# A change to a kernel

A Trainium2 kernel in Tile. Each change is traced through the code before it is run; then its result is given, and at the end why.

## The inputs

From the reference program:

~~~python
D_MODEL = 1024
BATCH = 1
SEQ = 512
DEPTH = 1
N_BRANCH = 4
MIX = D_MODEL // 4
ML_HEADS = 4
ML_DH = MIX // ML_HEADS
ML_CHUNK = 64
GLA_HEADS = 4
GLA_DH = MIX // GLA_HEADS
GLA_RANK = 16
GLA_TAU = 16.0
GLA_CHUNK = 16
CONF_WIDTH = 31
SC_WIDTH = 3
FFN_WIDTH = 3
FFN_HIDDEN = ((8 * D_MODEL // 3 + 255) // 256) * 256
EPS = 1e-6
IN_SPLITS = (
    ("ml_q", MIX), ("ml_k", MIX), ("ml_v", MIX), ("ml_o", MIX),
    ("ml_i", ML_HEADS), ("ml_f", ML_HEADS),
    ("gla_q", MIX), ("gla_k", MIX), ("gla_v", MIX), ("gla_r", MIX), ("gla_a", GLA_RANK),
    ("conf", 2 * MIX),
    ("sc", 3 * MIX),
    ("gate", N_BRANCH * D_MODEL),
)
IN_WIDTH = sum(w for _, w in IN_SPLITS)
POOL_WIDTH = D_MODEL // 2
POOL_GROUPS = 4
POOL_GROUP_DIM = POOL_WIDTH // POOL_GROUPS
POOL_WINDOWS = (2, 4, 8, 16)
N_HEADS = 8
HEAD_DIM = 64
ATTN_WIDTH = N_HEADS * HEAD_DIM
ROT_DIM = HEAD_DIM // 4
ROPE_THETA = 500000.0
IDX_HEADS = 8
IDX_DIM = 64
TOPK_MAX = 256
Q_BLOCK = 128
def setup_inputs(seed=0):
    out = dict(first_inputs(seed))
    for name, value in second_inputs(seed + 1).items():
        if name != "x":
            out[name + "_2"] = value
    return out
def setup_inputs(seed=0):
    import zlib
    import numpy as np
    out = dict(_drawn_inputs(seed))
    spreads = {}
    factors = {'tm_post_g': 3.066,
     'cm_post_g': 3.112,
     'ml_i_bias': 64.0,
     'ml_norm_g': 7.443,
     'gla_a_bias': 6.866,
     'gla_norm_g': 6.089,
     'conf_dw_b': 8.0,
     'conf_ln_g': 6.412,
     'conf_ln_b': 34.152,
     'conf_out_b': 25.09,
     'merge_gate_b': 8.0,
     'conv_b_2': 4.422,
     'norm_mix_g_2': 2.955,
     'norm_ffn_g_2': 3.384}
    for name, (base, spread) in spreads.items():
        noise = np.random.default_rng([zlib.crc32(name.encode()), seed]).standard_normal(out[name].shape)
        drawn = base * np.exp(spread * noise) if base else spread * noise
        out[name] = __import__('jax').numpy.asarray(drawn.astype(out[name].dtype))
    for name, factor in factors.items():
        out[name] = (out[name] * factor).astype(out[name].dtype)
    return out
~~~

## The kernel

This version passes the check below. Parts that the changes do not touch are left out, as marked.

~~~python
from contextlib import ExitStack
import numpy as np
import concourse.bass as bass
import concourse.tile as tile
from concourse import mybir
from concourse._compat import with_exitstack
F32 = mybir.dt.float32
F32R = mybir.dt.float32r
I32 = mybir.dt.int32
AF = mybir.ActivationFunctionType
ALU = mybir.AluOpType
AX = mybir.AxisListType
PSUM = bass.MemoryType.PSUM
S = 512
D = 1024
KT = D // 128
FF = 2816
KF = FF // 128
EPS = 1e-6
AHEAD = 400
HALVES = ((0, 256), (256, 512))
NEG = -1.0e30
FILL = -3.0e38
MARK = -3.4e38
VECS = [
    ("tm_pre_g", 8), ("tm_post_g", 8), ("cm_pre_g", 8), ("cm_post_g", 8), ("ada_b", 48), ("c", 8),
    ("if_bias", 1), ("ml_norm_g", 2), ("gla_a_bias", 2), ("gla_norm_g", 2),
    ("conf_dw_w", 62), ("conf_dw_b", 2), ("conf_ln_g", 2), ("conf_ln_b", 2), ("conf_out_b", 8),
    ("sc_dw_w", 6), ("merge_gate_b", 32), ("ffn_dw_w", 132),
    ("norm_mix_g_2", 8), ("pool_scale_2", 4), ("norm_ffn_g_2", 8), ("conv_w_2", 132), ("conv_b_2", 44),
]
VOFF = {}
_o = 0
for _n, _w in VECS:
    VOFF[_n] = _o
    _o += _w
VTOT = _o
VSTART = 88
MT1 = ["gq0", "gq1", "gk0", "gk1", "ifa", "ca0", "cg0", "ca1", "cg1", "gv0", "gv1",
       "mq0", "mq1", "mk0", "mk1", "mv0", "mv1", "gr0", "gr1", "mo0", "mo1",
       "sb0", "sc0", "sx0", "sb1", "sc1", "sx1"]
NST = 8
PP, P_Q, P_K, PV0, PV1, PG = 4, 3, 3, 8, 10, (0,0,0,0,0,12,12,12)
NF = 4
ADA_PE = (1,)
WSTEP = (1, 1, 1, 1, 1, 1, 1, 1)
XSTEP = (2, 2, 2, 2, 0, 0, 0, 0)
MT2 = ["ik", "iq0", "iq1", "iq2", "iq3", "p0", "p1", "p2", "p3", "v0", "v1", "v2", "v3",
       "q0", "q1", "q2", "q3", "k0", "k1", "k2", "k3"]
@with_exitstack
def block_kernel(ctx, tc, io, dbg=None):
    nc = tc.nc
    V, A, G, T = nc.vector, nc.scalar, nc.gpsimd, nc.tensor
    const = ctx.enter_context(tc.tile_pool(name="const", bufs=1))
    sm = ctx.enter_context(tc.tile_pool(name="sm", bufs=3))
    wr = ctx.enter_context(tc.tile_pool(name="wr", bufs=3))
    wh = ctx.enter_context(tc.tile_pool(name="wh", bufs=3))
    wl = ctx.enter_context(tc.tile_pool(name="wl", bufs=3))
    hp = ctx.enter_context(tc.tile_pool(name="hp", bufs=1))
    yp = ctx.enter_context(tc.tile_pool(name="yp", bufs=1))
    xp = ctx.enter_context(tc.tile_pool(name="xp", bufs=1))
    ps = ctx.enter_context(tc.tile_pool(name="ps", bufs=1, space=PSUM))
    PSB = {"acc": 3, "pa": 1, "pb": 1, "pc": 1, "tp": 2}
    def bank(tag):
        return ps.tile([128, 512], F32, tag=tag, name=tag, bufs=PSB[tag])
    vec = const.tile([128, VTOT], F32, name="vec")
    cst = const.tile([128, 129], F32, name="cst")
    ones = cst[:, 128:129]
    mod = const.tile([128, 48], F32, name="mod")
    gcols = const.tile([128, 4, 8], F32, name="gcols")
    G.memset(ones, 1.0)
    ident = cst[:, 0:128]
    def vcol(name, j):
        o = VOFF[name] + j
        return vec[:, o:o + 1]
    def vcols(name, n, j=0):
        o = VOFF[name] + j
        return vec[:, o:o + n]
    hmg, htap = vcols("merge_gate_b", 32), vcols("conf_dw_w", 62)
    hln_g, hln_b, hml_g, hgla_g = (vcols(n, 2) for n in ("conf_ln_g", "conf_ln_b", "ml_norm_g", "gla_norm_g"))
    def load_consts():
        nc.sync.dma_start(out=vec[:, VSTART:], in_=io["vec"][:, VSTART:])
        for t in (hmg, htap, hln_g, hln_b, hml_g, hgla_g):
            V.tensor_scalar(t, t, 0.5, None, op0=ALU.mult)
    def dump(name, ap):
        if dbg is not None and name in dbg:
            nc.sync.dma_start(out=dbg[name], in_=ap)
    floor = [0]
    def wraw(src, n=1024):
        raw = wr.tile([128, 1024], F32, tag="raw", name="raw")
        if src is not None:
            nc.sync.dma_start(out=raw[:, :n], in_=src)
        return raw[:, :n]
    def split(hi, lo, src):
        A.activation(hi, src, AF.Copy)
        V.tensor_sub(lo, src, hi.bitcast(F32))
    def wload(src, n=1024):
        with tc.high_priority(offset=max(1, min(AHEAD, tc.cur_priority - floor[0]))):
            raw = wraw(src, n)
            hi = wh.tile([128, 1024], F32R, tag="hi", name="hi")[:, :n]
            lo = wl.tile([128, 1024], F32R, tag="lo", name="lo")[:, :n]
            split(hi, lo, raw)
        return hi, lo
    def mm3(out, wh_, wl_, ah, al, start, stop):
        T.matmul(out, wh_, ah, start=start, stop=False)
        T.matmul(out, wh_, al, start=False, stop=False)
        T.matmul(out, wl_, ah, start=False, stop=stop)
    def gemm_w(acc, w, act, t0, t1, k0=0, k1=KT, last=KT):
        for k in range(k0, k1):
            sl = slice((k - k0) * 128, (k - k0 + 1) * 128)
            mm3(acc, w[0][:, sl], w[1][:, sl], act[0][:, k, t0:t1], act[1][:, k, t0:t1], k == 0, k == last - 1)
    def gemm(src, act):
        acc = bank("acc")
        gemm_w(acc, wload(src), act, 0, 512)
        return acc
    def gemm_t(srcs, act, out):
        kn = KT // len(srcs)
        n = 1024 // kn
        for i, src in enumerate(srcs):
            w = [t.rearrange("p (k n) -> p k n", n=n) for t in wload(src)]
            for b in range(4):
                t = slice(b * 128, (b + 1) * 128)
                for k in range(kn):
                    q = i * kn + k
                    ah, al = act[0][:, q, t], act[1][:, q, t]
                    for m, (a, x_) in enumerate(((ah, w[0]), (ah, w[1]), (al, w[0]))):
                        T.matmul(out[b], a, x_[:, k], start=(q == 0 and m == 0 and b * n % 512 == 0),
                                 stop=(q == KT - 1 and m == 2), skip_group_check=True)
    def hold(w, src):
        with tc.high_priority(offset=AHEAD):
            split(w[0], w[1], wraw(src))
        return w
    class Group:
        def __init__(self, srcs, slots, accs):
            n0 = len(srcs) - len(slots)
            self.accs = accs
            self.w = [wload(s) for s in srcs[:n0]]
            self.todo = list(zip(slots, srcs[n0:]))
            self.done = [[0, 0] for _ in srcs]
        def mm(self, m, k, half, act):
            t0, t1 = HALVES[half]
            sl = slice(k * 128, (k + 1) * 128)
            wh_, wl_ = self.w[m][0][:, sl], self.w[m][1][:, sl]
            a, ah, al = self.accs[m][:, t0:t1], act[0][:, k, t0:t1], act[1][:, k, t0:t1]
            for n, (w_, x_) in enumerate(((wh_, ah), (wh_, al), (wl_, ah))):
                T.matmul(a, w_, x_, start=(k == 0 and n == 0 and half == 0), stop=(k == KT - 1 and n == 2 and half == 1),
                         skip_group_check=True)
        def step(self, k, half, act, nlast=3):
            if self.todo:
                w, src = self.todo.pop(0)
                split(w[0], w[1], wraw(src))
                self.w.append(w)
            if half == 1 and KT - nlast <= k < KT - 1:
                return
            for m in range(len(self.w)):
                for q in range(self.done[m][half], k + 1):
                    self.mm(m, q, half, act)
                self.done[m][half] = k + 1
    def rsqrt(src, scale, n):
        s = sm.tile([128, 16], F32, tag="rs_s", name="rs_s")[:, :n]
        i = sm.tile([128, 16], I32, tag="rs_i", name="rs_i")[:, :n]
        y = sm.tile([128, 16], F32, tag="rs_y", name="rs_y")[:, :n]
        u = sm.tile([128, 16], F32, tag="rs_u", name="rs_u")[:, :n]
        V.tensor_scalar(s, src, scale, EPS, op0=ALU.mult, op1=ALU.add)
        V.tensor_scalar(i, s.bitcast(I32), 1, None, op0=ALU.logical_shift_right)
        V.tensor_scalar(y.bitcast(I32), i, -1, 0x5F3759DF, op0=ALU.mult, op1=ALU.add)
        if n <= 2:
            m = sm.tile([128, 2], F32, tag="rs_m", name="rs_m")[:, :n]
            V.tensor_scalar(m, src, -0.5 * scale, -0.5 * EPS, op0=ALU.mult, op1=ALU.add)
            for _ in range(3):
                for c in range(n):
                    yc, uc = y[:, c:c + 1], u[:, c:c + 1]
                    V.scalar_tensor_tensor(uc, yc, m[:, c:c + 1], yc, op0=ALU.mult, op1=ALU.mult)
                    V.scalar_tensor_tensor(yc, uc, 1.5, yc, op0=ALU.add, op1=ALU.mult)
            return y
        for _ in range(3):
            V.tensor_tensor(u, y, y, op=ALU.mult)
            V.scalar_tensor_tensor(u, u, -0.5, s, op0=ALU.mult, op1=ALU.mult)
            V.scalar_tensor_tensor(y, u, 1.5, y, op0=ALU.add, op1=ALU.mult)
        return y
    def colsum(out, parts, nb=4):
        for b in range(nb):
            for n, p in enumerate(parts):
                T.matmul(out[:, b:b + 1], p[:, b * 128:(b + 1) * 128], ones[:, 0:1], start=(n == 0),
                         stop=(n == len(parts) - 1))
    def rowcast(y, nb=4, rb=None):
        rb = bank("tp") if rb is None else rb
        for b in range(nb):
            T.transpose(rb[:, b * 128:(b + 1) * 128], y[:, b:b + 1].to_broadcast([128, 128]), ident)
        return rb
    def rowscale(parts, scale):
        pc = bank("tp")
        colsum(pc, parts)
        return rowcast(rsqrt(pc[:, 0:4], scale, 4))
    def accumulate(dst, x, tmp, first, **kw):
        A.activation(dst if first else tmp, x, AF.Square, **kw)
        if not first:
            V.tensor_tensor(dst, dst, tmp, op=ALU.add)
    def new_h():
        return (hp.tile([128, KT, 512], F32R, tag="hh", name="hh"),
                hp.tile([128, KT, 512], F32R, tag="hl", name="hl"))
    cb = const.tile([128, D], F32, name="cb")
    def ada(i):
        raw = wraw(io["ada"][i])
        V.scalar_tensor_tensor(raw, raw, 1.0, cb, op0=ALU.mult, op1=ALU.mult, accum_out=mod[:, i:i + 1])
        V.tensor_tensor(mod[:, i:i + 1], mod[:, i:i + 1], vcol("ada_b", i), op=ALU.add)
    def pre_gain(n, j, name):
        c = (8, 32)[n] + j
        V.scalar_tensor_tensor(gcols[:, 2 * n, j:j + 1], mod[:, c:c + 1], 1.0, vcol(name, j),
                               op0=ALU.add, op1=ALU.mult)
    def post_gain(n, j, name):
        c = (16, 40)[n] + j
        V.tensor_tensor(gcols[:, 2 * n + 1, j:j + 1], mod[:, c:c + 1], vcol(name, j), op=ALU.mult)
    class Post:
        def __init__(self, tmp, sums, x, y, gain):
            self.tmp, self.sums, self.x, self.y, self.gain = tmp, sums, x, y, gain
        def add(self, m, acc, t0=0, t1=512):
            n = t1 - t0
            s = [q[:, t0:t1] for q in self.sums]
            z, x, g = self.y[:, m, t0:t1], self.x[:, m, t0:t1], self.gain[:, m:m + 1]
            if m == 0:
                A.activation(s[0], acc, AF.Square)
# ... lines 223 to 236 left out
        def rows(self, t0, t1):
# ... lines 238 to 242 left out
            u = sm.tile([128, 4], F32, tag="pu", name="pu")[:, :nb]
# ... lines 244 to 254 left out
    s0 = const.tile([128, 4], F32, name="s0")
    half1 = ExitStack()
    sp4 = half1.enter_context(tc.tile_pool(name="sp4", bufs=4))
    def m4(name, dtype=F32):
        return sp4.tile([128, 1084], dtype, tag="m4", name=name)
    stage = ExitStack()
    qkp = stage.enter_context(tc.tile_pool(name="qkp", bufs=1))
    e3 = qkp.tile([128, 4, 2, 512], F32, tag="x3", name="e3")
    gq, gk = e3[:, 0], e3[:, 1]
    with tc.tile_pool(name="st", bufs=1) as st:
        def sraw(src):
            raw = st.tile([128, 1024], F32, tag="sraw", name="sraw", bufs=4)
            nc.sync.dma_start(out=raw, in_=src)
            return raw
        def ada_st(i):
            raw = sraw(io["ada"][i])
            V.scalar_tensor_tensor(raw, raw, 1.0, cb, op0=ALU.mult, op1=ALU.mult, accum_out=mod[:, i:i + 1])
        x0 = xp.tile([128, KT, 512], F32, tag="x", name="x0")
# ... lines 273 to 276 left out
        ccol = sm.tile([128, KT], F32, tag="ccol", name="ccol", bufs=1)
        A.activation(ccol, vcols("c", 8), AF.Silu)
        scb1 = sm.tile([128, KT], F32, tag="scb1", name="scb1", bufs=1)
        V.tensor_scalar(scb1, vcols("ada_b", 8, 8), 1.0, None, op0=ALU.add)
        wstf = [st.tile([128, NF, 1024], F32R, name=f"wst{n}") for n in range(2)]
        wst = [(wstf[0][:, m], wstf[1][:, m]) for m in range(NF)]
        wst += [(m4(f"whi{m}", F32R)[:, 0:1024], m4(f"wlo{m}", F32R)[:, 0:1024]) for m in range(NF, NST - 3)]
        accs = [bank(t) for t in ("acc", "acc", "acc", "pa", "pb", "pc", "tp")]
        done = [0] * NST
        ready = 0
        def steps(ms, act, j):
            for m in ms:
                for k in range(done[m], j + 1):
                    sl = slice(k * 128, (k + 1) * 128)
                    mm3(accs[m], wst[m][0][:, sl], wst[m][1][:, sl], act[0][:, k], act[1][:, k], k == 0, k == KT - 1)
                done[m] = j + 1
        ssx = st.tile([128, 512], F32, name="ssx")
        def xload(j):
            nc.sync.dma_start(out=x0[:, j], in_=io["xT"][:, j])
            sq = ssx if j == 0 else st.tile([128, 512], F32, tag="sq", name="sq", bufs=2)
            A.activation(sq, x0[:, j], AF.Square)
            if j:
                V.tensor_tensor(ssx, ssx, sq, op=ALU.add)
        nx = 0
        rx = None
        for j in range(KT):
# ... lines 303 to 318 left out
            if j not in (KT - 3, KT - 2):
                steps(range(min(ready, NF)), xg, j)
            if nx == KT and rx is None:
                pc = bank("tp")
                colsum(pc, [ssx])
# ... lines 324 to 326 left out
        for j in range(2):
            V.scalar_tensor_tensor(gq[:, j], accs[j], 0.125, rx, op0=ALU.mult, op1=ALU.mult)
        for j in range(2):
            V.tensor_tensor(gk[:, j], accs[2 + j], rx, op=ALU.mult)
        accs += [bank("acc") for _ in range(NST - 7)]
        load_consts()
        shp = bank("tp")
        for j in range(KT):
# ... lines 335 to 343 left out
            t = st.tile([128, 512], F32, tag="nt", name="nt", bufs=2)
# ... lines 345 to 349 left out
        shs = sm.tile([128, KT, 2], F32R, tag="sh", name="sh", bufs=1)
# ... lines 351 to 356 left out
        shr = st.tile([128, 512], F32, tag="nt", name="shr", bufs=2)[0:2]
# ... lines 358 to 361 left out
        shw = sm.tile([128, NF], F32, tag="shw", name="shw", bufs=1)
        V.tensor_reduce(shw, tp[:, 0:2 * NF].rearrange("p (m n) -> p m n", n=2), axis=AX.X, op=ALU.add)
        dump("h1", h[0].bitcast(F32))
    pend = dict(zip(MT1[NF:NST], accs[NF:]))
    floor[0] = tc.cur_priority
    with tc.tile_pool(name="p1", bufs=1) as p1:
        def t2(tag="tmp", bufs=3):
            return p1.tile([128, 512], F32, tag=tag, name=tag, bufs=bufs)
        def bo():
            return (p1.tile([128, 2, 512], F32R, tag="boh", name="boh", bufs=3),
                    p1.tile([128, 2, 512], F32R, tag="bol", name="bol", bufs=3))
        def acc_of(name):
            if name in pend:
                return pend.pop(name)
            return gemm(io["w1"][MT1.index(name)], h)
        def tok256(name):
            m = MT1.index(name + "0")
            out = [bank("acc").rearrange("p (b n) -> p b n", b=2) for _ in range(2)]
            gemm_t([io["w1"][m], io["w1"][m + 1]], h, [out[b // 2][:, b % 2] for b in range(4)])
            return out
        ifa = acc_of("ifa")
        rows = p1.tile([128, 4, 512], F32, tag="rows", name="rows")
# ... lines 384 to 398 left out
        e4 = p1.tile([128, 4, 2, 512], F32, tag="x4", name="e4")
        mq, mk, gv, go = (e4[:, n] for n in range(4))
        V.tensor_scalar(shw[:, 0:2], shw[:, 0:2], 0.125, None, op0=ALU.mult)
        u0 = m4("u0").rearrange("p (a b) -> p a b", a=2)
        G.memset(u0[:, :, 0:30], 0.0)
        cv = m4("cv")[:, 0:1024].rearrange("p (a b) -> p a b", a=2)
        for j in range(2):
            a = acc_of(f"ca{j}")
# ... lines 407 to 412 left out
        cx = p1.tile([128, 514], F32, name="cx")
        wa2 = p1.tile([128, 256], F32, name="wa2")
        nc.sync.dma_start(out=wa2[64:80], in_=io["gla_w_a2"])
        x1 = yp.tile([128, 4096], F32, tag="y", name="x1a")
        x2 = xp.tile([128, 4096], F32, tag="x", name="x2a")
# ... lines 418 to 431 left out
        fcol = p1.tile([128, 2, 16], F32, name="fcol")
# ... lines 433 to 462 left out
        def tokens(dst, src):
            tp = bank("tp")
            for b in range(4):
                T.transpose(tp[:, b * 128:(b + 1) * 128], src[:, b * 128:(b + 1) * 128], ident)
            A.activation(dst, tp.rearrange("p (b c) -> p b c", b=4) if dst.shape[1] == 4 else tp, AF.Copy)
# ... lines 468 to 474 left out
        for p in range(2):
# ... lines 476 to 500 left out
            for hh in range(2):
                r = slice(64 * hh, 64 * hh + 64)
                atp = bank(("pa", "pb")[hh])
                for b in range(4):
                    t = slice(b * 128, (b + 1) * 128)
                    T.matmul(atp[:, t], gk[r, p, t], gq[r, p, t])
                at = atz[hh]
                V.copy_predicated(at.rearrange("p b t -> p (b t)"), msk.bitcast(I32), atp)
                ats.append(at)
            o = bank("tp").rearrange("p (b c) -> p b c", b=4)
            for b in range(4):
                for hh in range(2):
                    T.matmul(o[:, b, hh * 64:hh * 64 + 64], ats[hh][:, b], gv[:, b, p * 128 + hh * 64:p * 128 + hh * 64 + 64],
                             start=(b == 0 and hh == 0), stop=False, skip_group_check=True)
                for c in range(4):
                    if b == 0 and c == 0:
                        continue
                    T.matmul(o[32 * c:32 * c + 32, b], gq[:, p, b * 128 + 32 * c:b * 128 + 32 * c + 32], sd[:, 4 * b + c],
                             start=False, stop=(b == 3 and c == 3), skip_group_check=True)
            sq = t2()
            A.activation(sq, o.rearrange("p b c -> p (b c)"), AF.Square)
            ss = sm.tile([128, 16], F32, tag="ss", name="ss")
# ... lines 523 to 534 left out
        mi = p1.tile([4, 4], F32, name="mi")
# ... lines 536 to 544 left out
        gs = p1.tile([4, 3], F32, name="gs")
# ... lines 546 to 562 left out
        dcol = p1.tile([128, 56], F32, name="dcol")
        A.activation(dcol[:, 0:40], tp[:, 0:40], AF.Copy)
        A.activation(dcol[:, 40:56], tp[:, 40:56], AF.Exp, scale=-1.0)
        mvt = m4("mv")[:, 0:1040]
        mv = mvt.rearrange("p (b h v) -> p b h v", b=4, h=4)
        G.memset(mv[:, :, :, 64:65], 1.0)
        for n, o in enumerate(tok256("mv")):
            A.activation(mv[:, 2 * n:2 * n + 2, :, 0:64], o.rearrange("p b (h v) -> p b h v", h=4), AF.Copy)
        num = m4("num")[:, 0:1040].rearrange("p (b h v) -> p b h v", b=4, h=4)
        joff = [0, 512, 896, 1152]
        for hd in range(4):
# ... lines 574 to 598 left out
        rd = sm.tile([128, 16], F32, tag="rd", name="rd")
# ... lines 600 to 605 left out
        ss = sm.tile([128, 16], F32, tag="ss", name="ss")
# ... lines 607 to 658 left out
        def conf_conv():
            for j in range(2):
                V.tensor_scalar(cv[:, j], u0[:, j, 0:512], htap[:, j:j + 1], vcol("conf_dw_b", j),
                                op0=ALU.mult, op1=ALU.add)
                for k in range(1, 31):
                    V.scalar_tensor_tensor(cv[:, j], u0[:, j, k:k + 512], htap[:, 2 * k + j:2 * k + j + 1], cv[:, j],
                                           op0=ALU.mult, op1=ALU.add)
# ... lines 666 to 687 left out
        ones256 = p1.tile([128, 128], F32, name="ones256")
        G.memset(ones256, 1.0 / 256.0)
        conf_conv()
        mrg = yp.tile([128, KT, 512], F32, tag="y", name="mrg")
# ... lines 692 to 694 left out
        for bi, b in enumerate(order):
            if bi == 3:
                mh = (p1.tile([128, KT, 512], F32R, tag="x4", name="mhh"),
                      qkp.tile([128, KT, 512], F32R, tag="x3", name="mhl"))
            yw = None
            for m in range(KT):
                if bi == 2 and m == 4:
                    br[2] = conf_norm()
                gt = gemm(io["wg"][b * KT + m], h)
# ... lines 704 to 731 left out
        x = xp.tile([128, KT, 512], F32, tag="x", name="x")
        for j in range(KT):
            nc.sync.dma_start(out=x[:, j], in_=io["xT"][:, j])
        y = yp.tile([128, KT, 512], F32, tag="y", name="y1")
        post = Post(t2, [t2("th", 3) for _ in range(3)], x, y, gcols[:, 1])
        NA = 4
# ... lines 738 to 740 left out
        for m in range(KT - NA, KT):
            if m == KT - NA:
                a = p1.tile([128, 2, 1024], F32R, tag="rows", name="hw")
# ... lines 744 to 757 left out
    def btmp():
        nbt[0] += 1
        return cb[:, nbt[0] % 4 * 256:nbt[0] % 4 * 256 + 256]
    def advance(x, y, r1, j, t0, t1):
        t = btmp()
        V.tensor_tensor(t, y[:, j, t0:t1], r1, op=ALU.mult)
        V.tensor_tensor(x[:, j, t0:t1], x[:, j, t0:t1], t, op=ALU.add)
    def normed(x, j, g, rb, sh, h, t0, t1):
        t = btmp()
        hi, lo = h[0][:, j, t0:t1], h[1][:, j, t0:t1]
        V.scalar_tensor_tensor(t, x[:, j, t0:t1], g, rb, op0=ALU.mult, op1=ALU.mult)
        if sh is None:
            split(hi, lo, t)
        else:
            A.activation(hi, t, AF.Identity, bias=sh)
            V.scalar_tensor_tensor(lo, t, sh, hi.bitcast(F32), op0=ALU.add, op1=ALU.subtract)
    ACC6 = ("acc", "acc", "acc", "pa", "pb", "pc")
    class Act:
        def __init__(self, make):
            self.make, self.tiles = make, {}
        def tile(self, n):
            if n not in self.tiles:
                self.tiles[n] = self.make(n)
            return self.tiles[n]
        def __getitem__(self, i):
            p, k, *t = i
            return self.tile(k // 2)[(p, k % 2, *t)]
    def ffn_act(pool, shared=()):
        def make(name):
            def f(n):
                if n in shared:
                    return m4(f"{name}{n}", F32R)[:, 0:1024].rearrange("p (k t) -> p k t", k=2)
                return pool.tile([128, 2, 512], F32R, name=f"{name}{n}")
            return f
        act = Act(make("act_h")), Act(make("act_l"))
        for a in act:
            for n in range(KF // 2):
                if n not in shared:
                    a.tile(n)
        return act
    def late(act, n):
        return [tuple(a.tile(m).rearrange("p k t -> p (k t)") for a in act) for m in range(8, 8 - n, -1)]
    def ffn_up(pool_t, up, act, h, first, taps, bias):
        for m in range(KF):
            e = []
            for s in range(2):
                i = s * KF + m
                acc = first[2 * m + s] if 2 * m + s < len(first) else gemm(up[2 * m + s], h)
                t = pool_t()
                if bias is None:
                    A.activation(t, acc, AF.Copy, scale=vcol(taps, 88 + i))
                else:
                    A.activation(t, acc, AF.Identity, scale=vcol(taps, 88 + i), bias=vcol(bias, i))
                V.scalar_tensor_tensor(t[:, 1:512], acc[:, 0:511], vcol(taps, 44 + i), t[:, 1:512],
                                       op0=ALU.mult, op1=ALU.add)
                V.scalar_tensor_tensor(t[:, 2:512], acc[:, 0:510], vcol(taps, i), t[:, 2:512],
                                       op0=ALU.mult, op1=ALU.add)
                e.append(t)
            A.activation(e[0], e[0], AF.Silu)
            V.tensor_tensor(e[0], e[0], e[1], op=ALU.mult)
            split(act[0][:, m], act[1][:, m], e[0])
    kcut = [(0, 8), (8, 16), (16, 22)]
    with tc.tile_pool(name="f1", bufs=1) as f1:
        def fe():
            return f1.tile([128, 512], F32, tag="ffe", name="ffe", bufs=5)
        act = ffn_act(f1, (9, 10))
        first = [bank(t) for t in ACC6]
        grp = Group([io["up1"][m] for m in range(6)], [(m4("g1h", F32R)[:, 0:1024], m4("g1l", F32R)[:, 0:1024]) for _ in range(2)] + late(act, 1), first)
        h = new_h()
        for n, (t0, t1) in enumerate(HALVES):
            for j in range(KT):
                advance(x, y, rbs[n][0], j, t0, t1)
                normed(x, j, gcols[:, 2, j:j + 1], rbs[n][1], mod[:, 24 + j:25 + j], h, t0, t1)
                grp.step(j, n, h)
        dump("x1", x)
        ffn_up(fe, io["up1"], act, h, first, "ffn_dw_w", None)
        y = yp.tile([128, KT, 512], F32, tag="y", name="y2")
        sums = [fe() for _ in range(3)]
        post = Post(fe, sums, x, y, gcols[:, 3])
        NB = 2
        def down(m, acc, t0, t1):
            for a, b in kcut:
                w = wload(io["dn1"][m][:, a * 128:b * 128], (b - a) * 128)
                gemm_w(acc, w, act, t0, t1, a, b, KF)
        for m in range(KT - NB):
            acc = bank("acc")
            down(m, acc, 0, 512)
            post.add(m, acc)
        rbs = []
        for t0, t1 in HALVES:
            for m in range(KT - NB, KT):
                acc = bank("acc")[:, 0:t1 - t0]
                down(m, acc, t0, t1)
                post.add(m, acc, t0, t1)
            rbs.append(post.rows(t0, t1))
        dump("y2", y)
    half1.close()
    with tc.tile_pool(name="p2", bufs=1) as p2:
        def t2(tag="tmp", bufs=4):
            return p2.tile([128, 512], F32, tag=tag, name=tag, bufs=bufs)
        cs = p2.tile([128, 2, 512], F32, tag="cs", name="cs")
        cos, sin = cs[:, 0], cs[:, 1]
        rc = p2.tile([128, 16], F32, name="rc")
        nc.sync.dma_start(out=cos, in_=io["cos"])
        nc.sync.dma_start(out=sin, in_=io["sin"])
        nc.sync.dma_start(out=rc, in_=io["rc"])
        sth = p2.tile([128, 4, 1024], F32R, tag="e1", name="sth")
        stl = p2.tile([128, 4, 1024], F32R, tag="e2", name="stl")
        first2 = [bank(t) for t in ACC6]
        grp = Group([io["w2"][m] for m in range(6)], [(sth[:, m], stl[:, m]) for m in range(3)], first2)
        h = new_h()
        for n, (t0, t1) in enumerate(HALVES):
            for j in range(KT):
                advance(x, y, rbs[n][0], j, t0, t1)
                normed(x, j, vcol("norm_mix_g_2", j), rbs[n][1], None, h, t0, t1)
                grp.step(j, n, h)
        dump("x2", x)
        e2 = p2.tile([128, 8, 512], F32, tag="e2", name="e2")
        vs = e2[:, 0:4]
        swap = list(range(8, 16)) + list(range(8)) + list(range(16, 32))
        def proj(name):
            m = MT2.index(name)
            return first2[m] if m < 6 else gemm(io["w2"][m], h)
        def rope(x, n=128):
            w = t2()
            V.stream_shuffle(w[:n], x, swap)
            V.tensor_tensor(x, x, cos[:n], op=ALU.mult)
            V.tensor_tensor(w[:n], w[:n], sin[:n], op=ALU.mult)
            V.tensor_tensor(x, x, w[:n], op=ALU.add)
        def stack(dst, x, e):
            r, r2 = slice(64 * e, 64 * e + 64), slice(64 - 64 * e, 128 - 64 * e)
            A.activation(dst[r], x[r], AF.Copy)
            V.tensor_sub(dst[r2], x[r], dst[r].bitcast(F32))
        ik = t2()
        iw = p2.tile([128, 512], F32, tag="iw", name="iw")
        acc = proj("ik")
        A.activation(iw[64:72], acc[64:72], AF.Copy)
        A.activation(ik[0:64], acc[0:64], AF.Copy)
        rope(ik[0:64], 64)
        ikk = p2.tile([128, 2, 512], F32R, tag="qa", name="ikk")
        for e in range(2):
            r = slice(64 * e, 64 * e + 64)
            A.activation(ikk[r, 0], ik[0:64], AF.Copy)
            V.tensor_sub(ikk[r, 1], ik[0:64], ikk[0:64, 0].bitcast(F32))
        tp = bank("tp")
        for b in range(1, 4):
            T.transpose(tp[:, 8 * b:8 * b + 8], iw[64:72, b * 128:(b + 1) * 128], ident[64:72, 64:72])
        wq = p2.tile([128, 32], F32, name="wq")
        A.activation(wq[:, 8:32], tp[:, 8:32], AF.Copy, scale=8.0 ** -0.5)
        iq = p2.tile([128, 8, 512], F32R, tag="e1", name="iq")
        for j in range(4):
            t = t2()
            A.activation(t, proj(f"iq{j}"), AF.Copy)
            rope(t)
            stack(iq[:, 2 * j], t, 0)
            stack(iq[:, 2 * j + 1], t, 1)
        moff = [0, 128, 384, 768]
        mb = p2.tile([128, 1280], F32, name="mb")
        G.memset(mb[:, 0:128], 0.0)
        G.affine_select(mb[:, 0:128], mb[:, 0:128], pattern=[[-1, 128]], base=0, channel_multiplier=1,
                        compare_op=ALU.is_ge, fill=NEG)
        bg = []
        def pump(n):
            for _ in range(min(n, len(bg))):
                bg.pop(0)()
        def topk_round(wk):
            m8 = sm.tile([128, 8], F32, tag="m8", name="m8")
            V.max(m8, wk)
            V.match_replace(wk, m8, wk, MARK)
        def score(b, hd):
            n = (b + 1) * 128
            wk = mb[:, moff[b]:moff[b] + n]
            r = slice(64 * (hd % 2), 64 * (hd % 2) + 64)
            t = slice(b * 128, (b + 1) * 128)
            sp = bank(("pa", "pb")[hd % 2])
            T.matmul(sp[:, :n], iq[:, hd, t], ikk[:, 0, :n], start=True, stop=False)
# ... lines 934 to 949 left out
        pw = p2.tile([128, 4, 128], F32, tag="iw", name="pw")
        nc.sync.dma_start(out=pw, in_=io["pw"])
        ub = p2.tile([128, 2, 528], F32, tag="ub", name="ub")
        G.memset(ub[:, :, 0:16], 0.0)
        mixl = p2.tile([128, 4, 512], F32R, tag="mixl", name="mixl")
        mixh = []
        def pool_w(g, d):
            pp = bank("tp")
            T.matmul(pp, pw[:, g], d)
            if g == 0:
                mixh.append(p2.tile([128, 4, 512], F32R, tag="iq", name="mixh"))
            A.activation(mixh[0][:, g], pp, AF.Copy, scale=vcol("pool_scale_2", g))
            V.scalar_tensor_tensor(mixl[:, g], pp, vcol("pool_scale_2", g), mixh[0][:, g].bitcast(F32),
                                   op0=ALU.mult, op1=ALU.subtract)
        todo = []
        for g in range(4):
            acc = proj(f"p{g}")
            if len(todo) > 1:
                todo.pop(0)()
            u = t2()
            A.activation(u, acc, AF.Copy)
# ... lines 971 to 983 left out
            V.scalar_tensor_tensor(sm_[:, w - 1:], sm_[:, w - 1:], 1.0 / w, u[:, w - 1:], op0=ALU.mult, op1=ALU.subtract)
            todo.append(lambda g=g, d=sm_: pool_w(g, d))
            pump(PP)
        vb = [bank(t) for t in ("acc", "acc", "pc", "tp")]
        m = MT2.index("v0")
        pump(PV0)
        gemm_t([io["w2"][m + n] for n in range(4)], h, vb)
        for b in range(4):
            A.activation(vs[:, b], vb[b], AF.Copy)
        for f in todo:
            f()
        pump(PV1)
        e1 = p2.tile([128, 2, 4, 512], F32, tag="e1", name="e1")
# ... lines 997 to 1003 left out
        mrg = yp.tile([128, KT, 512], F32, tag="y", name="mrg2")
        def gate(i):
            gt = gemm(io["wg2"][i], h)
            th = t2("th", 2)
            A.activation(th, gt, AF.Tanh, scale=0.5)
            return th
        def out4(src, m, w, b):
            if m % 2 == 0:
                w[0] = wload(src[m // 2])
            y = bank("acc")
            for k in range(4):
                o = ((m % 2) * 4 + k) * 128
                mm3(y, w[0][0][:, o:o + 128], w[0][1][:, o:o + 128], b[0][:, k], b[1][:, k], k == 0, k == 3)
            return y
        oh = p2.tile([128, 4, 512], F32R, tag="oh", name="oh")
        ol = p2.tile([128, 4, 512], F32R, tag="ol", name="ol")
        ob = {}
        def pair(j):
            if j % 2:
                qa = p2.tile([128, 2, 512], F32R, tag="qa", name="qa1")
                kl = p2.tile([128, 512], F32R, tag="iw", name="kl1")
            else:
                qa = p2.tile([128, 2, 528], F32R, tag="ub", name="qa0")
                kl = p2.tile([128, 512], F32R, tag="ik", name="kl0")
# ... lines 1028 to 1037 left out
        def head(b, j, e):
# ... lines 1039 to 1047 left out
            mn = sm.tile([128, 1], F32, tag="mn", name="mn")
            sm1 = sm.tile([128, 1], F32, tag="sm1", name="sm1")
            V.tensor_tensor_reduce(out=z, in0=sp[:, :n], in1=mb[:, moff[b]:moff[b] + n], op0=ALU.add, op1=ALU.min,
                                   scale=-0.125, scalar=3.0e38, accum_out=mn)
            A.activation(z, z, AF.Exp, scale=-1.0, bias=mn, accum_out=sm1)
            V.reciprocal(sm1, sm1)
            V.tensor_scalar(z, z, sm1, None, op0=ALU.mult)
            tp = bank("tp")
            for i in range(b + 1):
                T.transpose(tp[:, i * 128:(i + 1) * 128], z[:, i * 128:(i + 1) * 128], ident)
            pT = e2[:, 6 + e]
            A.activation(pT[:, :n], tp[:, :n], AF.Copy)
            for i in range(b + 1):
                T.matmul(o[r, t], vs[:, i, j * 128 + 64 * e:j * 128 + 64 * e + 64], pT[:, i * 128:(i + 1) * 128],
                         start=(i == 0), stop=(i == b))
            if b == 3 and e == 1:
                A.activation(oh[:, j], o, AF.Copy)
                V.tensor_sub(ol[:, j], o, oh[:, j].bitcast(F32))
        for j in range(4):
            bg.append(lambda j=j: pair(j))
            bg += [lambda b=b, j=j, e=e: head(b, j, e) for b in range(4) for e in range(2)]
        w = [None]
        for m in range(KT):
            th = gate(m)
            y = out4(io["wpp"], m, w, (mixh[0], mixl))
            V.scalar_tensor_tensor(mrg[:, m], th, 1.0, y, op0=ALU.add, op1=ALU.mult)
            pump(PG[m])
        pump(len(bg))
        dump("oh", oh.bitcast(F32))
        mh = (p2.tile([128, KT, 512], F32R, tag="e1", name="mh2"), p2.tile([128, KT, 512], F32R, tag="e2", name="ml2"))
        for m in range(KT):
            th = gate(KT + m)
            y = out4(io["wap"], m, w, (oh, ol))
            V.scalar_tensor_tensor(th, th, 1.0, y, op0=ALU.add, op1=ALU.mult)
            V.tensor_tensor(mrg[:, m], mrg[:, m], th, op=ALU.add)
            A.activation(mh[0][:, m], mrg[:, m], AF.Copy, scale=0.5)
            V.scalar_tensor_tensor(mh[1][:, m], mrg[:, m], 0.5, mh[0][:, m].bitcast(F32),
                                   op0=ALU.mult, op1=ALU.subtract)
        sx = p2.tile([128, 512], F32, tag="iw", name="sx")
        NC = 4
        def xadd(m, acc, t0, t1):
            xs = x[:, m, t0:t1]
            V.tensor_tensor(xs, xs, acc, op=ALU.add)
            sq = t2()[:, 0:t1 - t0]
            A.activation(sx if m == 0 else sq, xs, AF.Square)
            if m:
                V.tensor_tensor(sx[:, t0:t1], sx[:, t0:t1], sq, op=ALU.add)
        for m in range(KT - NC):
            xadd(m, gemm(io["wo2"][m], mh), 0, 512)
        hw = [p2.tile([128, 2, 1024], F32R, tag=t, name="hw" + t) for t in ("oh", "ol", "iq", "mixl")]
        held = [hold((hw[0][:, i], hw[1][:, i]) if i < 2 else (hw[2][:, i - 2], hw[3][:, i - 2]), io["wo2"][KT - NC + i])
                for i in range(NC)]
        rbs = []
        for t0, t1 in HALVES:
            for i in range(NC):
                acc = bank("acc")[:, 0:t1 - t0]
                gemm_w(acc, held[i], mh, t0, t1)
                xadd(KT - NC + i, acc, t0, t1)
            pc = bank("tp")
            colsum(pc, [sx[:, t0:t1]], 2)
            rbs.append(rowcast(rsqrt(pc[:, 0:2], 1.0 / D, 2), 2)[:, 0:256])
        dump("x3", x)
    with tc.tile_pool(name="f2", bufs=1) as f2:
        def fe():
            return f2.tile([128, 512], F32, tag="ffe", name="ffe", bufs=5)
        act = ffn_act(f2)
        first = [bank(t) for t in ACC6]
        grp = Group([io["up2"][m] for m in range(6)], late(act, 3), first)
        h = new_h()
        for n, (t0, t1) in enumerate(HALVES):
            for j in range(KT):
                normed(x, j, vcol("norm_ffn_g_2", j), rbs[n], None, h, t0, t1)
                grp.step(j, n, h)
        ffn_up(fe, io["up2"], act, h, first, "conv_w_2", "conv_b_2")
        gf = cb
        nc.sync.dma_start(out=gf, in_=io["gfin"].broadcast_to([128, D]))
        xt = yp.tile([128, 4, D], F32, tag="y", name="xt")
        for b in range(4):
            for jh in range(2):
                tp = bank("tp")
                for j in range(4):
                    T.transpose(tp[:, j * 128:(j + 1) * 128], x[:, jh * 4 + j, b * 128:(b + 1) * 128], ident)
                A.activation(xt[:, b, jh * 512:(jh + 1) * 512], tp, AF.Copy)
        LAST, HELD = 6, 4
        accs = [bank(t) for t in ("acc", "acc", "acc", "pa", "pb", "pc", "tp", "tp")]
        wts = {}
        lh, ll = new_h()
        lh = lh.rearrange("p a b -> p (a b)").rearrange("p (k n) -> p k n", k=HELD)
        ll = ll.rearrange("p a b -> p (a b)").rearrange("p (k n) -> p k n", k=HELD)
        def out_mm(k, b, n0, n1, hi, lo):
            t = slice(b * 128, (b + 1) * 128)
            o = accs[2 * b + n0 // 512][:, n0 % 512:n0 % 512 + n1 - n0]
            for i, (a, w) in enumerate(((0, hi), (0, lo), (1, hi))):
                T.matmul(o, act[a][:, k, t], w[:, n0:n1], start=(k == 0 and i == 0), stop=(k == KF - 1 and i == 2),
                         skip_group_check=True)
        for k in range(KF - LAST):
            hi, lo = wload(io["dn2"][k])
            for b in range(4):
                for nh in range(2):
                    out_mm(k, b, nh * 512, nh * 512 + 512, hi, lo)
        lw = [hold((lh[:, i], ll[:, i]), io["dn2"][KF - LAST + i]) for i in range(HELD)]
        lw += [wload(io["dn2"][k]) for k in range(KF - LAST + HELD, KF)]
        for b in range(4):
            ss = sm.tile([128, 4], F32, tag="fs", name="fs")
            for nh in range(2):
                n = slice(nh * 512, nh * 512 + 512)
                for i in range(LAST):
                    out_mm(KF - LAST + i, b, nh * 512, nh * 512 + 512, *lw[i])
                xs = xt[:, b, n]
                V.tensor_tensor(xs, xs, accs[2 * b + nh], op=ALU.add)
                sq = fe()
                A.activation(sq, xs, AF.Square, accum_out=ss[:, nh:nh + 1])
                if nh == 0:
                    V.tensor_tensor(xs, xs, gf[:, n], op=ALU.mult)
            V.tensor_tensor(ss[:, 0:1], ss[:, 0:1], ss[:, 1:2], op=ALU.add)
            r = rsqrt(ss[:, 0:1], 1.0 / D, 1)
            for nh in range(2):
                n = slice(nh * 512, nh * 512 + 512)
                if nh:
                    V.scalar_tensor_tensor(xt[:, b, n], xt[:, b, n], r, gf[:, n], op0=ALU.mult, op1=ALU.mult)
                else:
                    A.activation(xt[:, b, n], xt[:, b, n], AF.Copy, scale=r)
                nc.sync.dma_start(out=io["out"][b * 128:(b + 1) * 128, n], in_=xt[:, b, n])
def _tiles(w):
    k, m = w.shape
    return np.ascontiguousarray(w.reshape(k // 128, 128, m // 128, 128).transpose(2, 1, 0, 3)).reshape(m // 128, 128, k)
def _cols(v):
    v = np.asarray(v)
    return v.reshape(-1, 128).T
def _wide(w):
    n = w.shape[1]
    kn = 1024 // n
    return w.reshape(KT // kn, kn, 128, n).transpose(0, 2, 1, 3).reshape(KT // kn, 128, 1024)
def host_arrays(i):
# ... lines 1182 to 1219 left out
    def up(w):
        t = _tiles(w)
        return np.ascontiguousarray(t.reshape(2, KF, 128, D).transpose(1, 0, 2, 3).reshape(2 * KF, 128, D))
    a["up1"] = up(i["ffn_w_up"][0])
    a["dn1"] = _tiles(i["ffn_w_down"][0])
    v = np.zeros((128, VTOT), f)
    def put(n, t):
        v[:, VOFF[n]:VOFF[n] + t.shape[1]] = t
# ... lines 1228 to 1239 left out
    for n in MT2:
# ... lines 1241 to 1246 left out
        cols.append(t)
    a["w2"] = _tiles(np.concatenate(cols, 1))
    m = MT2.index("v0")
    a["w2"][m:m + 4] = _wide(w[:, 1536:2048])
    a["wg2"] = _tiles(w[:, 2632:])
    def four(w):
        return np.ascontiguousarray(w.reshape(4, 128, 4, 2, 128).transpose(2, 1, 3, 0, 4)).reshape(4, 128, 1024)
    a["wpp"] = four(i["w_pool_proj_2"][0])
    a["wap"] = four(i["w_attn_proj_2"][0])
    a["wo2"] = _tiles(i["w_out_2"][0])
    a["up2"] = up(i["w_up_2"][0])
    a["dn2"] = np.ascontiguousarray(i["w_down_2"][0]).reshape(KF, 128, D)
    a["pw"] = np.ascontiguousarray(i["pool_w_2"][0].transpose(1, 0, 2))
# ... lines 1260 to 1262 left out
    a["gmask"] = np.ascontiguousarray(np.tile(((s_ // 32 == t_ // 32) & (s_ <= t_)).astype(f), (1, 4)))
    half = 8
    inv = (1.0 / (f(500000.0) ** (np.arange(half, dtype=f) * f(2.0) / f(16)))).astype(f)
    ang = np.arange(S, dtype=f)[None, :] * inv[:, None]
    cos, sin = np.ones((128, S), f), np.zeros((128, S), f)
# ... lines 1268 to 1274 left out
def kernel(**inputs):
# ... lines 1276 to 1278 left out
    arrays, io = {}, {}
    for name, a in host_arrays(inputs).items():
        arrays[f"in_{name}_dram"] = a
        io[name] = nc.dram_tensor(f"in_{name}_dram", a.shape, mybir.dt.from_np(a.dtype), kind="ExternalInput").ap()
    io["out"] = nc.dram_tensor("out_0_dram", (S, D), F32, kind="ExternalOutput").ap()
# ... lines 1284 to 1288 left out
~~~

## The check

Each version is built for the chip and then run in the instruction-level simulator with its race detector on. The run must end, and the outputs must be finite and agree with the reference within bounds. A version can fail by a data race, a semaphore race, a deadlock, NaN or inf, wrong values, a read of memory that it has not written, or a refusal by the build. The simulator fills memory that was never written with NaN and refuses most reads of bytes that still belong to an earlier tile. Tile gives a tile its slot at its first write; tiles of one tag take their slots in the order in which the code first writes them, while other ready work may be reordered; a deadlock over slots is found when the kernel is built. The race detector takes semaphore waits and drains, with what follows from them, as order. Queue order serves between TensorE's matmuls and transposes, except in the row-tile case below; on another engine it does not order a compute instruction's write after an earlier compute instruction's read, whatever the distance. It also counts as data races, when nothing orders them, two engines on one PSUM bank and 32-partition quadrant, reads included; two matmuls from different row tiles of one tiling mode into one bank and quadrant; and two Pool instructions in which different Q7 cores both read or both write the same 16 partitions, the cores being counted from each operand's start partition. A wait on an engine's compute instruction covers its earlier compute instructions. Most reads of SBUF or PSUM bytes last written under another tensor's name are refused, padding included.

## Change 1, to the kernel above

~~~diff
--- before.py
+++ after.py
@@ -40,6 +40,9 @@
        "mq0", "mq1", "mk0", "mk1", "mv0", "mv1", "gr0", "gr1", "mo0", "mo1",
        "sb0", "sc0", "sx0", "sb1", "sc1", "sx1"]
 NST = 8
+AT1 = (0, 1, 8)
+AT2 = (0, 1, 2)
+AT3 = (0, 1, 2)
 PP, P_Q, P_K, PV0, PV1, PG = 4, 3, 3, 8, 10, (0,0,0,0,0,12,12,12)
 NF = 4
 ADA_PE = (1,)
@@ -131,8 +134,9 @@
             split(w[0], w[1], wraw(src))
         return w
     class Group:
-        def __init__(self, srcs, slots, accs):
+        def __init__(self, srcs, slots, accs, at):
             n0 = len(srcs) - len(slots)
+            self.at = list(at)
             self.accs = accs
             self.w = [wload(s) for s in srcs[:n0]]
             self.todo = list(zip(slots, srcs[n0:]))
@@ -146,13 +150,18 @@
                 T.matmul(a, w_, x_, start=(k == 0 and n == 0 and half == 0), stop=(k == KT - 1 and n == 2 and half == 1),
                          skip_group_check=True)
         def step(self, k, half, act, nlast=3):
-            if self.todo:
+            while self.at and self.at[0] <= half * KT + k:
+                self.at.pop(0)
                 w, src = self.todo.pop(0)
                 split(w[0], w[1], wraw(src))
                 self.w.append(w)
             if half == 1 and KT - nlast <= k < KT - 1:
                 return
             for m in range(len(self.w)):
+                if half:
+                    for q in range(self.done[m][0], KT):
+                        self.mm(m, q, 0, act)
+                    self.done[m][0] = KT
                 for q in range(self.done[m][half], k + 1):
                     self.mm(m, q, half, act)
                 self.done[m][half] = k + 1
@@ -822,7 +831,7 @@
             return f1.tile([128, 512], F32, tag="ffe", name="ffe", bufs=5)
         act = ffn_act(f1, (9, 10))
         first = [bank(t) for t in ACC6]
-        grp = Group([io["up1"][m] for m in range(6)], [(m4("g1h", F32R)[:, 0:1024], m4("g1l", F32R)[:, 0:1024]) for _ in range(2)] + late(act, 1), first)
+        grp = Group([io["up1"][m] for m in range(6)], [(m4("g1h", F32R)[:, 0:1024], m4("g1l", F32R)[:, 0:1024]) for _ in range(2)] + late(act, 1), first, AT1)
         h = new_h()
         for n, (t0, t1) in enumerate(HALVES):
             for j in range(KT):
@@ -864,7 +873,7 @@
         sth = p2.tile([128, 4, 1024], F32R, tag="e1", name="sth")
         stl = p2.tile([128, 4, 1024], F32R, tag="e2", name="stl")
         first2 = [bank(t) for t in ACC6]
-        grp = Group([io["w2"][m] for m in range(6)], [(sth[:, m], stl[:, m]) for m in range(3)], first2)
+        grp = Group([io["w2"][m] for m in range(6)], [(sth[:, m], stl[:, m]) for m in range(3)], first2, AT2)
         h = new_h()
         for n, (t0, t1) in enumerate(HALVES):
             for j in range(KT):
@@ -1112,7 +1121,7 @@
             return f2.tile([128, 512], F32, tag="ffe", name="ffe", bufs=5)
         act = ffn_act(f2)
         first = [bank(t) for t in ACC6]
-        grp = Group([io["up2"][m] for m in range(6)], late(act, 3), first)
+        grp = Group([io["up2"][m] for m in range(6)], late(act, 3), first, AT3)
         h = new_h()
         for n, (t0, t1) in enumerate(HALVES):
             for j in range(KT):
~~~

### Trace

1. The hunks in order.
 - Constants `AT1 = (0, 1, 8)`, `AT2 = (0, 1, 2)` and `AT3 = (0, 1, 2)` are added.
 - `Group.__init__` takes `at` and stores a copy of it.
 - `step` pops `todo` when `self.at[0] <= half * KT + k`, instead of once on every call while `todo` is non-empty. This touches tag `raw`, the held slots and the `w` list.
 - `step` gains, when `half` is 1, a catch-up loop over half 0 for each weight. This touches columns 0:256 of the accumulators and `done[m][0]`.
 - The three constructions pass `AT1` (slots: two m4 pairs and act tile 8), `AT2` (`sth`/`stl` 0..2) and `AT3` (act tiles 8, 7, 6).

2. Constants and constructor. Do the lengths agree with `todo`? Group 1 has 6 sources and 2 + 1 = 3 slots, so n0 = 3 and `todo` has 3 entries against 3 in `AT1`. Group 2 has 3 slots and group 3 has `late(act, 3)`, each against 3 entries. No `todo.pop(0)` meets an empty list and no slot stays unused. `list(at)` leaves the module tuple unchanged.

3. Pop times. `half * KT + k` runs 0..15, once per call. For groups 2 and 3 the pops fall at calls 0, 1 and 2. The old `if self.todo` popped at the same calls. For group 1 the pops are at (half 0, k=0), (half 0, k=1) and (half 1, k=0). The `while` pops one entry per call each time, because the next entry is always larger than the current index. The pop stands before the early return, and call 8 has k=0, so no pop is lost to the return at k = 5, 6.

4. The matmuls of group 1, by hand.
 - Call 0: `w` has 4 entries; m=0..3 run q=0 of half 0.
 - Call 1: m=4 joins and runs q=0, 1.
 - Call 7: m=0..4 run q=7, giving `done[m][0]` = 8. No return applies at half 0.
 - Call 8: m=5 joins. For m=0..4, `range(8, 8)` is empty and half 1 q=0 runs. For m=5, `range(0, 8)` issues all of half 0 and then half 1 q=0.
 - Calls 9 to 12 run k=1..4; calls 13 and 14 return; call 15 runs q=5, 6, 7 for every m.
 Each m gets 8 x 3 products in each half, exactly once, and ends at `done` = [8, 8].

5. Does the start flag still hit first in bank `pc`, which m=5 uses? `start=(k == 0 and n == 0 and half == 0)` is true for the first product of the catch-up loop. The Trainium skill, on PSUM, says `first_mm` clears the bits of the whole 2 KiB bank over the written quadrants, and later matmuls overwrite where a bit is clear and add where it is set. Columns 0:256 are started and summed, then columns 256:512 find clear bits at half 1 q=0 and overwrite. Had half 1 gone first, the start would have cleared its bits; the catch-up stands before the half 1 loop, so that does not arise. The stop is at half 1, k=7, n=2, which is m=5's last product.

6. For groups 2 and 3 the catch-up is always empty: all six weights are in the list by call 2 and reach 8 in half 0 at call 7. Their emitted instructions are unchanged in number and order.

7. Are the catch-up operands alive? `act[0][:, k, 0:256]` and the `act[1]` counterpart are `hh` and `hl`, written by `normed` for j=0..7 during n=0. No later line rewrites those columns; n=1 writes only 256:512, and `ffn_up` still reads the full tiles through `gemm(up[...], h)`. All eight j of half 0 are emitted before call 8.

8. The third slot. `late(act, 1)` gives tiles 8 of both acts. In f1 `shared` is (9, 10), so tile 8 is an own f1 tile with its own name as tag. `split` at call 8 writes all 1024 columns of each before m=5's matmuls read them. The next writer is `ffn_up` at m = 16, 17 (`k // 2` = 8), after `first[5]` is complete and consumed; the tracked write-after-read against the matmuls orders it. The slot's first write is later than before, and nothing between calls 2 and 8 reads it.

9. Can the late raw tile deadlock? Tag `raw` has 3 buffers, `hi` and `lo` 3 each. The three initial loads keep their `hi` and `lo` until call 15. `ffn_up` begins its loads at `up[6]` with high priority, and their raws cannot be released before `hi` is free. If three of them took all raw slots ahead of the call 8 raw, m=5 would lack its weight and its matmuls would wait. Tiles of one tag are first written in code order, though: initial 3, calls 0, 1, 8, then `up[6]`. The sixth raw needs only a free slot, such as the third's, freed by that weight's initial split. That split needs the third `hi`/`lo` slot, released by earlier work. A deadlock does not form.

10. The m4 tag with 4 buffers. The group's four m4 tiles are written at calls 0 and 1, as before. Tiles 9 and 10 of both acts are first written in `ffn_up` at m=18 and m=20, long after call 15 releases the group's four. The sixth weight, which joins at call 8, touches no m4 tile.

11. Bank `pc` itself. Its first write moves from call 2 to call 8. No code between them makes another `pc` tile: `advance` and `normed` use `cb` slices and `rbs`. The body of `rows` is partly left out. If it keeps a result in `pc` until half 1, the later first write only loosens the requirement. The bank's next users come later in code. Cross-engine access, `ffn_up` reading `first[5]` with ScalarE and VectorE, follows its final matmul by dependency.

12. Operand legality. The catch-up uses the same 128x128 float32r weight slices and [128, 256] moving slices as other `mm` calls. The weight is produced by `A.activation` and `V.tensor_sub` into F32R tiles, SBUF to SBUF. All matmuls cover 128 rows, so no row tiles are mixed. Buffer sizes do not change, so no space sum arises.

13. Weighing. No fault survives. The riskiest new access is m=5's half 0 catch-up at call 8: it reads act tile 8 just written by `split(w[0], w[1], wraw(src))` and starts `pc`. It is closed by `for q in range(self.done[m][0], KT)` standing ahead of the half 1 loop, and the raw slot order by code order of first writes. The forecast is that the version passes.

Verdict before the run: it passes the check (chance of passing: 94 in 100).

### Result

The version passed the check.

## Why change 1 passed

A near version read memory that it had not written, or went out of bounds:

~~~text
RuntimeError: Attempt to read data for psum tensor pc_4188 (id: 164) accessed memory that's potentially conflicting with
  - pc_2881 (line 68, id: 116)
~~~

From that version to this one:

~~~diff
--- before.py
+++ after.py
@@ -159,4 +159,8 @@
                 return
             for m in range(len(self.w)):
+                if half:
+                    for q in range(self.done[m][0], KT):
+                        self.mm(m, q, 0, act)
+                    self.done[m][0] = KT
                 for q in range(self.done[m][half], k + 1):
                     self.mm(m, q, half, act)
~~~

The riskiest case is the sixth weight of the first group. `AT1 = (0, 1, 8)` brings it in at call 8, with half 1 and k=0, after all eight half 0 calls. Its bank is `pc`, the sixth entry of `ACC6`.

The loop `for q in range(self.done[m][0], KT)` issues its eight half 0 steps, 24 matmuls, before its first half 1 step. They write columns 0:256. The first of them carries `start`, whose condition needs `half == 0`. By the Trainium skill on PSUM, that clears the bits of the whole bank, so columns 256:512 then begin by overwriting.

The near version lacks exactly these lines. There, m=5 issues only half 1: columns 0:256 of the new tile are never written, and no matmul carries `start`. In `ffn_up`, `first[5]` would then be read over all 512 columns by `A.activation`. The message names a read of `pc_4188` that conflicts with the older `pc_2881`, which fits m=5's first half 1 matmul: without a `start` it adds onto columns 256:512, where the older tile's matmuls left the bits set. It does not name the reading instruction, so that matmul is likely. The deciding rule, that most reads of bytes that still belong to an earlier tile are refused, comes from the stated check, and the message shows it applied here. The missing `start` is the fault that the message fits, and the unwritten columns 0:256 are a second fault of that version. What it would do on the chip was not run.

The other two groups receive all six weights by call 2, so their catch-up is empty.

The trace in hindsight. The forecast was right. Steps 4 and 5 decided it: m=5 joins at call 8, runs q=0..7 of half 0, starts bank `pc` there, and only then runs half 1. Recounted, every weight gets 24 products per half, with the pause at calls 13 and 14 and the rest at call 15. Step 5 considered the wrong order of the halves but not the absence of half 0, which is what the near version shows. Step 11 rested partly on the left-out body of `rows`. The pass settles its doubt about the later first write of `pc`, and the slot doubts of steps 9 and 10, for the build and the simulator only.

To carry over. When a change delays the point at which a weight joins a two-half accumulation, count for that late weight that every column its reader takes is written, and that the `start` matmul of its bank is issued first.
